# Two-block transformer forward pass over 256 tokens with a hand-planned schedule

A Trainium2 kernel in Tile, and a series of changes to it. Each change is traced through the code, then its result is given.

The kernel runs 256 tokens, with 256 context tokens modulated beside them as further keys and values, through modulation, window pooling, neighbour attention, an MLP, two gated feed-forward layers, two block-causal attentions and a final norm. Large products go through `mm3`, which multiplies high and low F32R parts made by `split` with three matmuls into one PSUM accumulation. `Plan` records the instructions given to it as ops with their dependencies, each `mm3` as one op, and `Plan.order` list-schedules the ops over the five engines. It grants tile slots per tag in rank order, with at most `ooo` tiles of a tag out of order. `nc.emit()` then issues the ops in that planned order under `tc.manual_schedule()`, and a slot returns once the last op on its tile is done.

## The inputs

The reference program's inputs, by name, type and shape:

~~~text
x: float32 [1, 256, 1024]
c: float32 [1, 1024]
ctx: float32 [1, 256, 1024]
c_ctx: float32 [1024]
w_mod: float32 [1, 1024, 6144]
b_mod: float32 [1, 6144]
g_pre_mix: float32 [1, 1024]
g_post_mix: float32 [1, 1024]
g_pre_mlp: float32 [1, 1024]
g_post_mlp: float32 [1, 1024]
w_in: float32 [1, 1024, 2048]
pool_w: float32 [1, 4, 128, 128]
pool_scale: float32 [1, 512]
rpb: float32 [1, 8, 15, 31]
w_out: float32 [1, 1024, 1024]
w_mlp_in: float32 [1, 1024, 4096]
w_mlp_out: float32 [1, 4096, 1024]
ffn1_norm_2: float32 [1, 1024]
ffn1_w_gate_2: float32 [1, 1024, 2816]
ffn1_w_up_2: float32 [1, 1024, 2816]
ffn1_w_down_2: float32 [1, 2816, 1024]
mix_norm_2: float32 [1, 1024]
w_in_2: float32 [1, 1024, 1952]
a_q_norm_2: float32 [1, 64]
a_k_norm_2: float32 [1, 64]
a_rel_bias_2: float32 [1, 8, 257]
b_q_lat_norm_2: float32 [1, 256]
b_w_uq_2: float32 [1, 256, 768]
b_kv_lat_norm_2: float32 [1, 128]
b_w_ukv_2: float32 [1, 128, 1024]
b_q_nope_norm_2: float32 [1, 64]
b_q_rope_norm_2: float32 [1, 32]
b_k_nope_norm_2: float32 [1, 64]
b_k_rope_norm_2: float32 [1, 32]
w_out_2: float32 [1, 1024, 1024]
ffn2_norm_2: float32 [1, 1024]
ffn2_w_gate_2: float32 [1, 1024, 2816]
ffn2_w_up_2: float32 [1, 1024, 2816]
ffn2_w_down_2: float32 [1, 2816, 1024]
final_norm_2: float32 [1, 1024]
~~~

## The kernel

This version passes the check below.

~~~python
from contextlib import ExitStack, contextmanager
import numpy as np
import concourse.bass as bass
import concourse.tile as tile
from concourse import mybir
from concourse._compat import with_exitstack
from concourse.masks import make_identity
F32 = mybir.dt.float32
F32R = mybir.dt.float32r
AF = mybir.ActivationFunctionType
ALU = mybir.AluOpType
AX = mybir.AxisListType
EPS = 1e-6
NU = 16
D = 1024
DFF = 4096
DFF2 = 2816
NEG = -1e30
BIG = 3.0e38
C_SC = 0
C_G1 = 16
C_BSH = 24
C_BSC = 32
C_PS = 40
C_AQ = 44
C_AK = 45
C_LAT = 46
C_BQ = 49
C_BK = 50
C_N = 51
class Plan:
    LAT = 100.0
    class Engine:
        def __init__(self, plan, name, real):
            self.plan, self.name, self.real = plan, name, real
        def __getattr__(self, method):
            return lambda *a, **k: self.plan.add(self, method, a, k)
    def __init__(self, nc):
        self.ops, self.tags, self.tile_tag, self.hist, self.masks = [], {}, {}, {}, {}
        self.open = None
        for name in ("tensor", "vector", "scalar", "gpsimd", "sync"):
            setattr(self, name, Plan.Engine(self, name, getattr(nc, name)))
    def tile(self, pool, shape, dtype, tag, bufs, name, ooo=0):
        t = pool.tile(shape, dtype, tag=tag, bufs=bufs, name=name)
        g = self.tags.setdefault(tag, {"free": [0.0] * bufs, "order": [], "ooo": ooo})
        self.tile_tag[t.tensor.name] = tag
        g["order"].append(t.tensor.name)
        return t
    def region(self, ap):
        key = (ap.tensor.name, tuple(map(tuple, ap.ap)), ap.offset)
        if key not in self.masks:
            size = 1
            for n in ap.tensor.shape[1:]:
                size *= n
            p0, f0 = divmod(ap.offset, size)
            at = np.array([f0])
            for st, n in key[1][1:]:
                at = np.unique((at[:, None] + st * np.arange(n)[None, :]).ravel()) if st else at
            if bass.MemoryType.PSUM in str(ap.space):
                at = np.unique(at // 512)
            m = 0
            for lo, hi in _runs(at):
                m |= ((1 << (hi - lo)) - 1) << lo
            self.masks[key] = (p0, p0 + key[1][0][1], m)
        return self.masks[key]
    def add(self, eng, method, a, k):
        wr = [k["out"] if "out" in k else a[0]] + ([k["accum_out"]] if k.get("accum_out") is not None else [])
        rd = [v for v in list(a) + list(k.values()) if isinstance(v, bass.AP)]
        i = len(self.ops) if self.open is None else self.open
        if i == len(self.ops):
            self.ops.append({"eng": eng.name, "calls": [], "deps": set(), "cost": 0.0, "tiles": set()})
            if self.open is None and self.grouping:
                self.open = i
        op = self.ops[i]
        op["calls"].append((eng.real, method, a, k))
        op["cost"] += self.cost(eng.name, method, wr[0], rd)
        for ap in rd:
            is_w = any(ap is w for w in wr)
            name = ap.tensor.name
            if "DRam" in type(ap.tensor).__name__:
                continue
            op["tiles"].add(name)
            p0, p1, m = self.region(ap)
            keep = []
            for (j, q0, q1, n, w) in self.hist.get(name, []):
                if (w or is_w) and q0 < p1 and p0 < q1 and m & n:
                    if j != i:
                        op["deps"].add(j)
                    if is_w and p0 <= q0 and q1 <= p1 and not (n & ~m):
                        continue
                keep.append((j, q0, q1, n, w))
            if not (keep and keep[-1] == (i, p0, p1, m, is_w)):
                keep.append((i, p0, p1, m, is_w))
            self.hist[name] = keep
    grouping = False
    @contextmanager
    def group(self):
        self.grouping = True
        yield
        self.grouping, self.open = False, None
    def cost(self, eng, method, out, rd):
        n = 1
        for d in out.shape[1:]:
            n *= d
        psum = any(bass.MemoryType.PSUM in str(r.space) for r in rd)
        if eng == "sync":
            return 128 * n * 4 / 370.0
        if eng == "tensor":
            if method == "transpose":
                return 60.0 + 0.4 * n
            if rd[1].dtype == F32R:
                return max(0.4167 * n * (4 if n < 256 else 1), 60.0)
            return max(1.7 * n, 450.0)
        if eng == "vector":
            fast = not psum and method in ("tensor_copy", "tensor_scalar", "memset")
            return 196.0 + n * (0.53 if fast else 1.04)
        if eng == "scalar":
            return 205.0 + n * 0.836
        return 300.0 + n * 2.3
    def order(self):
        ops = self.ops
        n = len(ops)
        succ = [[] for _ in range(n)]
        for i, op in enumerate(ops):
            op["n"] = len(op["deps"])
            for j in op["deps"]:
                succ[j].append(i)
        users, firsts = {}, {}
        for i, op in enumerate(ops):
            for t in op["tiles"]:
                if t in self.tile_tag:
                    users[t] = users.get(t, 0) + 1
                    if users[t] == 1:
                        firsts.setdefault(i, []).append(t)
        for tag, g in self.tags.items():
            g["order"] = [t for ts in firsts.values() for t in ts if self.tile_tag[t] == tag]
            g["rank"] = {t: r for r, t in enumerate(g["order"])}
            g["head"], g["got"] = 0, set()
        held = set()
        new = [[t for t in sorted(op["tiles"], key=lambda t: self.tags[self.tile_tag[t]]["rank"][t] if t in users else 0) if t in users] for op in ops]
        free = {e: 0.0 for e in ("tensor", "vector", "scalar", "gpsimd", "sync")}
        cand = {e: {} for e in free}
        ready = [0.0] * n
        last = {}
        for i, op in enumerate(ops):
            if not op["n"]:
                cand[op["eng"]][i] = 0.0
        out = []
        def slot(i):
            at = 0.0
            need = {}
            for t in new[i]:
                if t not in held:
                    need.setdefault(self.tile_tag[t], []).append(t)
            for tag, ts in need.items():
                g = self.tags[tag]
                if len(g["free"]) < len(ts):
                    return None
                for c, t in enumerate(ts):
                    if g["rank"][t] != g["head"] + c and len(g["got"]) + 1 > g["ooo"]:
                        return None
                at = max(at, sorted(g["free"])[len(ts) - 1])
            return at
        while len(out) < n:
            best = None
            for e, cs in cand.items():
                if not cs:
                    continue
                pick = None
                looked = 0
                for i in sorted(cs):
                    looked += 1
                    if looked > 400:
                        break
                    r = cs[i]
                    if new[i]:
                        s = slot(i)
                        if s is None:
                            continue
                        r = max(r, s)
                    st = max(free[e], r)
                    if pick is None or st < pick[0]:
                        pick = (st, i)
                        if st <= free[e]:
                            break
                if pick and (best is None or pick < best[:2]):
                    best = (pick[0], pick[1], e)
            if best is None:
                for tag, g in self.tags.items():
                    print(tag, len(g["free"]), g["head"], g["order"][g["head"]:g["head"] + 3], sorted(g["got"]), "held", [t for t in g["order"][:g["head"]] if users[t]])
                for e_, cs in cand.items():
                    print(e_, [(i, ops[i]["calls"][0][1], [t for t in ops[i]["tiles"]]) for i in sorted(cs)[:3]])
            assert best is not None, "no op can go on"
            st, i, e = best
            del cand[e][i]
            op = ops[i]
            end = st + op["cost"]
            free[e] = end
            done = end + (2000.0 if e == "sync" else 0.0)
            out.append(i)
            for t in new[i]:
                if t in held:
                    continue
                held.add(t)
                g = self.tags[self.tile_tag[t]]
                g["free"].remove(min(g["free"]))
                g["got"].add(g["rank"][t])
                while g["head"] in g["got"]:
                    g["got"].remove(g["head"])
                    g["head"] += 1
            for t in op["tiles"]:
                if t in users:
                    users[t] -= 1
                    last[t] = max(last.get(t, 0.0), done)
                    if not users[t]:
                        self.tags[self.tile_tag[t]]["free"].append(last[t] + self.LAT)
            for j in succ[i]:
                o = ops[j]
                ready[j] = max(ready[j], done + (0.0 if o["eng"] == e else self.LAT))
                o["n"] -= 1
                if not o["n"]:
                    cand[o["eng"]][j] = ready[j]
        self.end = max(free.values())
        return out
    def emit(self):
        for i in self.order():
            for real, method, a, k in self.ops[i]["calls"]:
                getattr(real, method)(*a, **k)
def _runs(at):
    cut = np.flatnonzero(np.diff(at) != 1) + 1
    for part in np.split(at, cut):
        yield int(part[0]), int(part[-1]) + 1
@with_exitstack
def body(ctx: ExitStack, tc: tile.TileContext, a, out):
    real = tc.nc
    nc = Plan(real)
    const = ctx.enter_context(tc.tile_pool(name="const", bufs=1))
    rawp = ctx.enter_context(tc.tile_pool(name="raw", bufs=1))
    whp = ctx.enter_context(tc.tile_pool(name="wh", bufs=1))
    wlp = ctx.enter_context(tc.tile_pool(name="wl", bufs=1))
    rowp = ctx.enter_context(tc.tile_pool(name="row", bufs=1))
    up = ctx.enter_context(tc.tile_pool(name="u", bufs=1))
    tp = ctx.enter_context(tc.tile_pool(name="t2", bufs=1))
    sp = ctx.enter_context(tc.tile_pool(name="small", bufs=1))
    pacc = ctx.enter_context(tc.tile_pool(name="pacc", bufs=1, space=bass.MemoryType.PSUM))
    pwk = ctx.enter_context(tc.tile_pool(name="pwk", bufs=1, space=bass.MemoryType.PSUM))
    names = {}
    def nm(s):
        names[s] = names.get(s, 0) + 1
        return f"{s}{names[s]}"
    def U(dt=F32):
        return nc.tile(up, [128, 1024], dt, "u", NU, nm("u"))
    def ROW():
        return nc.tile(rowp, [128, 1024], F32, "row", 5, nm("row"))
    def T2(dt=F32):
        return nc.tile(tp, [128, 512], dt, "t", 6, nm("t"), ooo=2)
    def S(n=1):
        return nc.tile(sp, [128, 16], F32, "s", 24, nm("s"), ooo=12)[:, :n]
    def WK():
        return nc.tile(pwk, [128, 512], F32, "wk", 4, nm("wk"), ooo=2)
    def ACC():
        return nc.tile(pacc, [128, 1024], F32, "acc", 2, nm("acc"))
    def slab(src):
        rows, cols = src.shape
        kt = rows // 128
        raw = nc.tile(rawp, [128, 1024], F32, "raw", 4, nm("raw"))[:, :kt * cols]
        nc.sync.dma_start(raw.rearrange("p (k c) -> p k c", k=kt), src.rearrange("(k p) c -> p k c", p=128))
        return raw, kt
    def weights(src):
        raw, kt = slab(src)
        wh = nc.tile(whp, [128, 1024], F32R, "wh", 6, nm("wh"))[:, :raw.shape[1]]
        wl = nc.tile(wlp, [128, 1024], F32R, "wl", 6, nm("wl"))[:, :raw.shape[1]]
        split(wh, wl, raw)
        return wh.rearrange("p (k c) -> p k c", k=kt), wl.rearrange("p (k c) -> p k c", k=kt)
    def slabs(src, rows):
        got = []
        for r in range(0, src.shape[0], rows):
            n = min(rows, src.shape[0] - r)
            wh, wl = weights(src[r:r + n])
            got += [(wh[:, k], wl[:, k]) for k in range(n // 128)]
        return got
    def mm3(o, lh, ll, rh, rl, start, stop):
        with nc.group():
            nc.tensor.matmul(o, lh, rh, start=start, stop=False)
            nc.tensor.matmul(o, lh, rl, start=False, stop=False)
            nc.tensor.matmul(o, ll, rh, start=False, stop=stop)
    def split(hi, lo, src, scale=None):
        if scale is None:
            nc.scalar.activation(hi, src, AF.Copy)
            nc.vector.tensor_tensor(lo, src, hi, op=ALU.subtract)
        else:
            nc.scalar.activation(hi, src, AF.Copy, scale=scale)
            nc.vector.scalar_tensor_tensor(lo, src, scale, hi, op0=ALU.mult, op1=ALU.subtract)
    def rstd_of(src, n_inv_sqrt, junk):
        ms = S()
        nc.scalar.activation(junk, src, AF.Square, scale=n_inv_sqrt, accum_out=ms)
        r = S()
        nc.vector.tensor_scalar(ms, ms, EPS, None, op0=ALU.add)
        nc.gpsimd.tensor_tensor(r, ms, nhalf[:, 0:1], op=ALU.pow)
        return r
    def bcast(t, src):
        nc.sync.dma_start(t, src.unsqueeze(0).to_broadcast([128, src.shape[0]]) if len(src.shape) == 1 else src.to_broadcast([128, src.shape[1]]))
    cols = const.tile([128, C_N], F32, name="cols")
    nc.sync.dma_start(cols, a["cols"])
    ident = const.tile([128, 128], F32, name="ident")
    make_identity(real, ident)
    mask = const.tile([128, 256], F32, name="mask")
    nc.gpsimd.memset(mask, 0.0)
    nc.gpsimd.memset(mask[0:64, 192:256], NEG)
    nhalf = const.tile([128, 16], F32, name="nhalf")
    nc.gpsimd.memset(nhalf, -0.5)
    ones = const.tile([128, 128], F32, name="ones")
    nc.gpsimd.memset(ones, 1.0)
    P = nc.gpsimd
    rtab = const.tile([128, 2, 2, 2, 32], F32, name="rtab")
    x = const.tile([128, 2, 1024], F32, name="x")
    cin = cols[:, C_SC:C_SC + 16]
    e = S(16)
    nc.scalar.activation(e, cin, AF.Exp, scale=-1.0)
    d = S(16)
    nc.vector.tensor_scalar(d, e, 1.0, None, op0=ALU.add)
    scv = const.tile([128, 16], F32, name="scv")
    nc.vector.reciprocal(d, d)
    nc.vector.tensor_tensor(scv, cin, d, op=ALU.mult)
    sch = const.tile([128, 16], F32R, name="sch")
    scl = const.tile([128, 16], F32R, name="scl")
    split(sch, scl, scv)
    wm = a["w_mod"]
    xin = [None, None]
    xnT = [nc.tile(up, [128, 2, 512], F32, "u", NU, nm("xnT")) for _ in range(4)]
    def load_tokens(s, src):
        if s == 0:
            nc.sync.dma_start(x, src.rearrange("(t p) d -> p t d", p=128))
            return [x[:, 0, :], x[:, 1, :]]
        r = []
        for t in range(2):
            c_ = U()
            nc.sync.dma_start(c_, src[t * 128:(t + 1) * 128, :])
            r.append(c_)
        return r
    def norm_tokens(s, tiles):
        for t in range(2):
            xn = U()
            r = rstd_of(tiles[t], 1.0 / 32, xn)
            nc.vector.tensor_scalar(xn, tiles[t], r, None, op0=ALU.mult)
            for b in range(2):
                ps = WK()
                for k in range(4):
                    nc.tensor.transpose(ps[:, k * 128:(k + 1) * 128], xn[:, (b * 4 + k) * 128:(b * 4 + k + 1) * 128], ident)
                for j in range(2):
                    o = xnT[b * 2 + j][:, :, s * 256 + t * 128:s * 256 + (t + 1) * 128]
                    i = ps[:, j * 256:(j + 1) * 256].rearrange("p (k c) -> p k c", k=2)
                    if j == 0:
                        nc.vector.tensor_copy(o, i)
                    else:
                        nc.scalar.activation(o, i, AF.Copy)
    tx = load_tokens(0, a["x"])
    tcx = load_tokens(1, a["ctx"])
    modT = const.tile([128, 2, 8, 2], F32, name="modT")
    def mod_block(which, half):
        c0 = which * 1024 + half * 512
        ps = WK()
        w = slabs(wm[:, c0:c0 + 512], 256)
        for k in range(8):
            mm3(ps[0:2, :], sch[:, 2 * k:2 * k + 2], scl[:, 2 * k:2 * k + 2], *w[k], k == 0, k == 7)
        row = T2()
        nc.vector.tensor_copy(row[0:2, :], ps[0:2, :])
        pt = WK()
        for k in range(4):
            nc.tensor.transpose(pt[:, 2 * k:2 * k + 2], row[0:2, k * 128:(k + 1) * 128], ident[0:2, 0:2])
        o = modT[:, which, half * 4:half * 4 + 4, :]
        b = cols[:, (C_BSH if which == 0 else C_BSC) + half * 4:][:, 0:4].unsqueeze(2).to_broadcast([128, 4, 2])
        nc.vector.tensor_tensor(o, pt[:, 0:8].rearrange("p (k j) -> p k j", k=4), b, op=ALU.add)
        if which == 1:
            g = cols[:, C_G1 + half * 4:C_G1 + half * 4 + 4].unsqueeze(2).to_broadcast([128, 4, 2])
            nc.vector.scalar_tensor_tensor(o, o, 1.0, g, op0=ALU.add, op1=ALU.mult)
    hTh = [nc.tile(up, [128, 2, 512], F32R, "u", NU, nm("hTh")) for _ in range(4)]
    hTl = [nc.tile(up, [128, 2, 512], F32R, "u", NU, nm("hTl")) for _ in range(4)]
    def modulate(half):
        for k in range(half * 4, half * 4 + 4):
            src = xnT[k // 2][:, k % 2, :]
            for s in range(2):
                sl = src[:, s * 256:(s + 1) * 256]
                nc.vector.tensor_scalar(sl, sl, modT[:, 1, k, s:s + 1], modT[:, 0, k, s:s + 1], op0=ALU.mult, op1=ALU.add)
            split(hTh[k // 2][:, k % 2, :], hTl[k // 2][:, k % 2, :], src)
    mod_block(0, 0)
    norm_tokens(0, tx)
    mod_block(1, 0)
    norm_tokens(1, tcx)
    modulate(0)
    mod_block(0, 1)
    mod_block(1, 1)
    modulate(1)
    win = a["w_in"]
    def hh(k):
        return hTh[k // 2][:, k % 2, :], hTl[k // 2][:, k % 2, :]
    uN = [U(F32R), U(F32R)]
    w = slabs(win[:, 0:512], 256)
    ps = [WK(), WK()]
    for k in range(8):
        xh, xl = hh(k)
        for t in range(2):
            ts_ = slice(t * 128, (t + 1) * 128)
            mm3(ps[t], xh[:, ts_], xl[:, ts_], *w[k], k == 0, k == 7)
    for t in range(2):
        split(uN[0][:, t * 512:(t + 1) * 512], uN[1][:, t * 512:(t + 1) * 512], ps[t])
    catT = [U(F32R), None, U(F32R), None]
    inv = U()
    bcast(inv, a["invc"])
    win_t = []
    for t in range(2):
        w32 = nc.tile(rawp, [128, 1024], F32, "raw", 4, nm("raw"))
        nc.sync.dma_start(w32, a["winm"][t * 128:(t + 1) * 128, :])
        wr = U(F32R)
        nc.scalar.activation(wr, w32, AF.Copy)
        win_t.append(wr)
    poolw = nc.tile(rawp, [128, 1024], F32, "raw", 4, nm("raw"))[:, 0:512]
    nc.sync.dma_start(poolw.rearrange("p (g d) -> p g d", g=4), a["pool_w"].rearrange("g p d -> p g d"))
    pwh, pwl = T2(F32R), T2(F32R)
    split(pwh, pwl, poolw)
    dT, dh = U(), U(F32R)
    for g in range(4):
        ps = WK()[:, 0:256]
        gs = slice(g * 256, (g + 1) * 256)
        for t in range(2):
            for i in range(2):
                nc.tensor.matmul(ps, uN[i][:, t * 512 + g * 128:t * 512 + (g + 1) * 128], win_t[t][:, gs], start=t == 0 and i == 0, stop=t == 1 and i == 1)
        nc.vector.tensor_tensor(dT[:, gs], ps, inv[:, gs], op=ALU.mult)
    dl = U(F32R)
    split(dh, dl, dT)
    for g in range(4):
        ps = WK()[:, 0:256]
        gs, fs = slice(g * 256, (g + 1) * 256), slice(g * 128, (g + 1) * 128)
        mm3(ps, pwh[:, fs], pwl[:, fs], dh[:, gs], dl[:, gs], True, True)
        split(catT[0][:, gs], catT[2][:, gs], ps, scale=cols[:, C_PS + g:C_PS + g + 1])
    kT = [U(F32R), U(F32R), U(F32R), U(F32R)]
    w = slabs(win[:, 1024:1536], 256)
    ps = [ACC(), ACC()]
    for k in range(8):
        xh, xl = hh(k)
        wh, wl = w[k]
        for f in range(4):
            fs = slice(f * 128, (f + 1) * 128)
            mm3(ps[f // 2][:, (f % 2) * 512:(f % 2 + 1) * 512], wh[:, fs], wl[:, fs], xh, xl, k == 0, k == 7)
    for i in range(2):
        split(kT[i], kT[2 + i], ps[i])
    qT = [U(F32R), U(F32R)]
    w = slabs(win[:, 512:1024], 256)
    ps = [WK(), WK()]
    for k in range(8):
        xh, xl = hh(k)
        wh, wl = w[k]
        for f in range(4):
            fs = slice(f * 128, (f + 1) * 128)
            mm3(ps[f // 2][:, (f % 2) * 256:(f % 2 + 1) * 256], wh[:, fs], wl[:, fs], xh[:, 0:256], xl[:, 0:256], k == 0 and f % 2 == 0, k == 7 and f % 2 == 1)
    for i in range(2):
        split(qT[0][:, i * 512:(i + 1) * 512], qT[1][:, i * 512:(i + 1) * 512], ps[i], scale=0.125)
    nbt = [const.tile([128, 512], F32, name=f"nbt{i}") for i in range(3)]
    for i in range(3):
        nc.gpsimd.memset(nbt[i][:, 256:512], 0.0)
    n_att = 0
    catT[1], catT[3] = U(F32R), U(F32R)
    def att_P(p, t):
        PTh = nc.tile(up, [128, 4, 2, 128], F32R, "pt", 4, nm("PTh"))
        PTl = nc.tile(up, [128, 4, 2, 128], F32R, "pt", 4, nm("PTl"))
        for j in range(2):
            h = 2 * p + j
            b = nbt[(4 * p + 2 * t + j) % 3]
            nc.sync.dma_start(b[:, 0:256], a["nbias"][h, t * 128:(t + 1) * 128, :])
            r0 = j * 64
            q0 = p * 256 + t * 128
            ps = WK()
            kc = (p % 2) * 512
            mm3(ps, qT[0][r0:r0 + 64, q0:q0 + 128], qT[1][r0:r0 + 64, q0:q0 + 128], kT[p // 2][r0:r0 + 64, kc:kc + 512], kT[2 + p // 2][r0:r0 + 64, kc:kc + 512], True, True)
            s_ = T2()
            nm_ = S()
            nc.vector.tensor_tensor_reduce(s_, ps, b, scale=-1.0, scalar=BIG, op0=ALU.add, op1=ALU.min, accum_out=nm_)
            den = S()
            nc.scalar.activation(s_, s_, AF.Exp, scale=-1.0, bias=nm_, accum_out=den)
            rv = S()
            nc.vector.reciprocal(rv, den)
            nc.vector.tensor_scalar(s_, s_, rv, None, op0=ALU.mult)
            pt = WK()
            for k in range(4):
                nc.tensor.transpose(pt[:, k * 128:(k + 1) * 128], s_[:, k * 128:(k + 1) * 128], ident)
            split(PTh[:, :, j, :], PTl[:, :, j, :], pt.rearrange("p (k c) -> p k c", k=4))
        return PTh, PTl
    def att_O(p, t, PTh, PTl):
        po = WK()
        for k in range(4):
            vs = slice((k % 2) * 512 + p * 128, (k % 2) * 512 + p * 128 + 128)
            mm3(po[:, 0:256], vN[k // 2][:, vs], vN[2 + k // 2][:, vs], PTh[:, k].rearrange("p j c -> p (j c)"), PTl[:, k].rearrange("p j c -> p (j c)"), k == 0, k == 3)
        for j in range(2):
            rs = slice(j * 64, j * 64 + 64)
            cs = slice(p * 256 + t * 128, p * 256 + t * 128 + 128)
            split(catT[1][rs, cs], catT[3][rs, cs], po[rs, j * 128:(j + 1) * 128])
    units = [(p, t) for p in range(4) for t in range(2)]
    ahead = [att_P(*units[0]), att_P(*units[1])]
    vN = [U(F32R), U(F32R), U(F32R), U(F32R)]
    w = slabs(win[:, 1536:2048], 256)
    ps = [ACC(), ACC()]
    for k in range(8):
        xh, xl = hh(k)
        for t in range(4):
            ts_ = slice(t * 128, (t + 1) * 128)
            mm3(ps[t // 2][:, (t % 2) * 512:(t % 2 + 1) * 512], xh[:, ts_], xl[:, ts_], *w[k], k == 0, k == 7)
    for i in range(2):
        split(vN[i], vN[2 + i], ps[i])
    for i in range(8):
        if i + 2 < 8:
            ahead.append(att_P(*units[i + 2]))
        att_O(*units[i], *ahead[i])
    def mod_row(i, grow, plus_one):
        o = ROW()
        bcast(o, a["bm"][i])
        g = None
        if grow is not None:
            g = ROW()
            bcast(g, a["rows"][grow])
        mac = ROW()
        for k in range(8):
            raw = nc.tile(rawp, [128, 1024], F32, "rawm", 2, nm("rawm"))
            nc.sync.dma_start(raw, wm[k * 128:(k + 1) * 128, i * 1024:(i + 1) * 1024])
            if k == 0:
                nc.vector.tensor_scalar(mac, raw, scv[:, 0:1], None, op0=ALU.mult)
            else:
                nc.vector.scalar_tensor_tensor(mac, raw, scv[:, 2 * k:2 * k + 1], mac, op0=ALU.mult, op1=ALU.add)
        for hf in range(2):
            ps = WK()
            cs = slice(hf * 512, hf * 512 + 512)
            nc.tensor.matmul(ps, ones, mac[:, cs], start=True, stop=True)
            nc.vector.tensor_tensor(o[:, cs], ps, o[:, cs], op=ALU.add)
            if plus_one:
                nc.vector.scalar_tensor_tensor(o[:, cs], o[:, cs], 1.0, g[:, cs], op0=ALU.add, op1=ALU.mult)
            elif g is not None:
                nc.vector.tensor_tensor(o[:, cs], o[:, cs], g[:, cs], op=ALU.mult)
        return o
    def gemm_B(accs, lh, ll, w, first, last, tiles=(0, 1)):
        n = len(w)
        steps = [(k, t) for t in tiles for k in range(n)] if last else [(k, t) for k in range(n) for t in tiles]
        for k, t in steps:
            wh, wl = w[k]
            for hf in range(2):
                cs = slice(hf * 512, (hf + 1) * 512)
                mm3(accs[t][:, cs], lh(k, t), ll(k, t), wh[:, cs], wl[:, cs], first and k == 0, last and k == n - 1)
    def add_normed(accs, gt):
        for t in range(2):
            junk = U()
            r = rstd_of(accs[t], 1.0 / 32, junk)
            nc.vector.scalar_tensor_tensor(junk, accs[t], r, gt, op0=ALU.mult, op1=ALU.mult)
            nc.vector.tensor_tensor(x[:, t, :], x[:, t, :], junk, op=ALU.add)
    def prenorm(gain, shift=None):
        xTh = [U(F32R), U(F32R)]
        xTl = [U(F32R), U(F32R)]
        for t in range(2):
            xn = U()
            r = rstd_of(x[:, t, :], 1.0 / 32, xn)
            nc.vector.scalar_tensor_tensor(xn, x[:, t, :], r, gain, op0=ALU.mult, op1=ALU.mult)
            if shift is not None:
                nc.vector.tensor_tensor(xn, xn, shift, op=ALU.add)
            for b in range(2):
                ps = WK()
                for k in range(4):
                    kk = b * 4 + k
                    nc.tensor.transpose(ps[:, k * 128:(k + 1) * 128], xn[:, kk * 128:(kk + 1) * 128], ident)
                cs = slice(t * 128, t * 128 + 128)
                split(xTh[b].rearrange("p (k c) -> p k c", k=4)[:, :, cs], xTl[b].rearrange("p (k c) -> p k c", k=4)[:, :, cs], ps.rearrange("p (k c) -> p k c", k=4))
        return xTh, xTl
    def hidden(xTh, xTl, src, c0):
        ps = WK()
        w = slabs(src[:, c0:c0 + 256], 512)
        for k in range(8):
            wh, wl = w[k]
            cs = slice((k % 4) * 256, (k % 4) * 256 + 256)
            for j in range(2):
                fs = slice(j * 128, (j + 1) * 128)
                mm3(ps[:, j * 256:(j + 1) * 256], wh[:, fs], wl[:, fs], xTh[k // 4][:, cs], xTl[k // 4][:, cs], k == 0 and j == 0, k == 7 and j == 1)
        return ps
    accs = [ACC(), ACC()]
    wo = a["w_out"]
    def cl(i):
        return lambda k, t: catT[i + k // 4][:, (k % 4) * 256 + t * 128:(k % 4) * 256 + t * 128 + 128]
    for g in range(2):
        w = slabs(wo[g * 512:(g + 1) * 512, :], 128)
        gemm_B(accs, lambda k, t: cl(0)(g * 4 + k, t), lambda k, t: cl(2)(g * 4 + k, t), w, g == 0, g == 1)
    gt1 = mod_row(2, 0, False)
    B2 = mod_row(3, None, False)
    A2 = mod_row(4, 1, True)
    add_normed(accs, gt1)
    xTh, xTl = prenorm(A2, B2)
    gt2 = mod_row(5, 2, False)
    accs = [ACC(), ACC()]
    def hsl(H):
        return lambda k, t: H[:, k * 256 + t * 128:k * 256 + t * 128 + 128]
    for g in range(8):
        H32, Hh = U(), U(F32R)
        Hl = U(F32R)
        for f in range(2):
            ps = hidden(xTh, xTl, a["w_mlp_in"], g * 512 + f * 256)
            cs = slice(f * 512, f * 512 + 512)
            r_ = T2()
            nc.scalar.activation(r_, ps, AF.Relu)
            nc.scalar.activation(H32[:, cs], r_, AF.Square)
            split(Hh[:, cs], Hl[:, cs], H32[:, cs])
        w = slabs(a["w_mlp_out"][g * 512:(g + 1) * 512, :], 128)
        gemm_B(accs, hsl(Hh), hsl(Hl), w, g == 0, g == 7)
    add_normed(accs, gt2)
    def gain_row(i):
        g = ROW()
        bcast(g, a["rows"][i])
        return g
    def ffn(gain, wg, wu, wd):
        xTh, xTl = prenorm(gain)
        accs = [ACC(), ACC()]
        ng = (DFF2 + 511) // 512
        for g in range(ng):
            n = min(512, DFF2 - g * 512)
            H32, Hh = U(), U(F32R)
            Hl = U(F32R)
            for f in range(n // 256):
                cs = slice(f * 512, f * 512 + 512)
                pg = hidden(xTh, xTl, wg, g * 512 + f * 256)
                e = T2()
                nc.scalar.activation(e, pg, AF.Silu)
                pu = hidden(xTh, xTl, wu, g * 512 + f * 256)
                nc.vector.tensor_tensor(H32[:, cs], pu, e, op=ALU.mult)
                split(Hh[:, cs], Hl[:, cs], H32[:, cs])
            w = slabs(wd[g * 512:g * 512 + n, :], 128)
            gemm_B(accs, hsl(Hh), hsl(Hl), w, g == 0, g == ng - 1)
        for t in range(2):
            nc.vector.scalar_tensor_tensor(x[:, t, :], accs[t], 0.5, x[:, t, :], op0=ALU.mult, op1=ALU.add)
    ffn(gain_row(3), a["ffn1_w_gate_2"], a["ffn1_w_up_2"], a["ffn1_w_down_2"])
    for i, (cst, gg) in enumerate((("cos", "ropeg"), ("sin", "ropegs"))):
        tb = const.tile([128, 2, 32], F32, name=nm("tb"))
        nc.sync.dma_start(tb, a[cst].rearrange("(t p) d -> p t d", p=128))
        for qk in range(2):
            gb = const.tile([128, 32], F32, name=nm("gb"))
            nc.sync.dma_start(gb, a[gg][qk].unsqueeze(0).to_broadcast([128, 32]))
            P.tensor_tensor(rtab[:, :, i, qk, :], tb, gb.unsqueeze(1).to_broadcast([128, 2, 32]), op=ALU.mult)
    gq = const.tile([128, 2], F32, name="gq")
    nc.vector.tensor_scalar(gq[:, 0:1], cols[:, C_AQ:C_AQ + 1], 0.125, None, op0=ALU.mult)
    nc.vector.tensor_scalar(gq[:, 1:2], cols[:, C_BQ:C_BQ + 1], float(96 ** -0.5), None, op0=ALU.mult)
    xTh, xTl = prenorm(gain_row(4))
    def xl_(xT):
        return lambda k, t: xT[k // 4][:, (k % 4) * 256 + t * 128:(k % 4) * 256 + t * 128 + 128]
    def proj_N(c0, n):
        w = slabs(a["w_in_2"][:, c0:c0 + n], 256)
        ps = [WK(), WK()]
        for k in range(8):
            for t in range(2):
                mm3(ps[t][:, 0:n], xl_(xTh)(k, t), xl_(xTl)(k, t), *w[k], k == 0, k == 7)
        return ps
    pl = proj_N(1536, 416)
    latT = [nc.tile(up, [128, 3, 256], F32R, "u", NU, nm("latT")) for _ in range(2)]
    kpe = const.tile([128, 2, 32], F32, name="kpe")
    def rope(dst, src, t, qk, H):
        C = rtab[:, t, 0, qk, :].unsqueeze(1).to_broadcast([128, H, 32])
        Sn = rtab[:, t, 1, qk, :]
        t1 = nc.tile(tp, [128, H, 32], F32, "rp", 2, nm("rp"))
        for i in range(2):
            nc.vector.tensor_tensor(t1[:, :, i * 16:(i + 1) * 16], src[:, :, (1 - i) * 16:(2 - i) * 16], Sn[:, i * 16:(i + 1) * 16].unsqueeze(1).to_broadcast([128, H, 16]), op=ALU.mult)
        nc.vector.tensor_tensor(src, src, C, op=ALU.mult)
        nc.vector.tensor_tensor(dst, src, t1, op=ALU.add)
    for t in range(2):
        ps = pl[t]
        junk = T2()
        ms = S(3)
        nc.scalar.activation(junk[:, 0:256], ps[:, 0:256], AF.Square, scale=1.0 / 16, accum_out=ms[:, 0:1])
        nc.scalar.activation(junk[:, 256:384], ps[:, 256:384], AF.Square, scale=1.0 / 8, accum_out=ms[:, 1:2])
        nc.scalar.activation(junk[:, 384:416], ps[:, 384:416], AF.Square, scale=1.0 / 4, accum_out=ms[:, 2:3])
        r = S(3)
        nc.vector.tensor_scalar(r[:, 0:1], ms[:, 0:1], EPS, None, op0=ALU.add)
        nc.vector.tensor_scalar(r[:, 1:3], ms[:, 1:3], 0.5, EPS, op0=ALU.mult, op1=ALU.add)
        nc.gpsimd.tensor_tensor(r, r, nhalf[:, 0:3], op=ALU.pow)
        ln = T2()
        nc.vector.tensor_scalar(ln[:, 0:256], ps[:, 0:256], r[:, 0:1], None, op0=ALU.mult)
        nc.vector.tensor_scalar(ln[:, 256:384], ps[:, 256:384], r[:, 1:2], None, op0=ALU.mult)
        nc.vector.tensor_scalar(ln[:, 384:416], ps[:, 384:416], r[:, 2:3], None, op0=ALU.mult)
        rope(kpe[:, t:t + 1, :], ln[:, 384:416].unsqueeze(1), t, 1, 1)
        pt = WK()
        for k in range(3):
            nc.tensor.transpose(pt[:, k * 128:(k + 1) * 128], ln[:, k * 128:(k + 1) * 128], ident)
        lg = T2()
        lg3 = lg[:, 0:384].rearrange("p (k c) -> p k c", k=3)
        nc.vector.tensor_tensor(lg3, pt[:, 0:384].rearrange("p (k c) -> p k c", k=3), cols[:, C_LAT:C_LAT + 3].unsqueeze(2).to_broadcast([128, 3, 128]), op=ALU.mult)
        split(latT[0][:, :, t * 128:(t + 1) * 128], latT[1][:, :, t * 128:(t + 1) * 128], lg3)
    def head_rstd(src, H, dim, sq_scale, junk):
        nc.scalar.activation(junk, src, AF.Square, scale=sq_scale)
        ss = S(H)
        nc.vector.tensor_reduce(ss, junk, axis=AX.X, op=ALU.add)
        r = S(H)
        f = 1.0 / (sq_scale * sq_scale * dim)
        if f == 1.0:
            nc.vector.tensor_scalar(r, ss, EPS, None, op0=ALU.add)
        else:
            nc.vector.tensor_scalar(r, ss, f, EPS, op0=ALU.mult, op1=ALU.add)
        r2 = S(H)
        nc.gpsimd.tensor_tensor(r2, r, nhalf[:, 0:H], op=ALU.pow)
        return r2
    def qk_A(c0, gain):
        pp = proj_N(c0, 512)
        Th, Tl = U(F32R), U(F32R)
        for t in range(2):
            src = pp[t].rearrange("p (h d) -> p h d", h=8)
            qn = T2()
            q3 = qn.rearrange("p (h d) -> p h d", h=8)
            r = head_rstd(src, 8, 64, 0.125, q3)
            nc.vector.tensor_tensor(q3, src, r.unsqueeze(2).to_broadcast([128, 8, 64]), op=ALU.mult)
            pt = WK()
            for p in range(4):
                nc.tensor.transpose(pt[:, p * 128:(p + 1) * 128], qn[:, p * 128:(p + 1) * 128], ident)
            v3 = lambda T_: T_.rearrange("p (k c) -> p k c", k=4)[:, :, t * 128:(t + 1) * 128]
            split(v3(Th), v3(Tl), pt.rearrange("p (k c) -> p k c", k=4), scale=gain)
        return Th, Tl
    qA = qk_A(0, gq[:, 0:1])
    kA = qk_A(512, cols[:, C_AK:C_AK + 1])
    vA = [U(F32R), U(F32R)]
    pv = proj_N(1024, 512)
    for t in range(2):
        split(vA[0][:, t * 512:(t + 1) * 512], vA[1][:, t * 512:(t + 1) * 512], pv[t])
    catT = [U(F32R) for _ in range(4)]
    def block_causal(qk, bias, v, cat):
        for p in range(4):
            PTh = nc.tile(up, [128, 2, 3, 128], F32R, "pt", 4, nm("PTh"))
            PTl = nc.tile(up, [128, 2, 3, 128], F32R, "pt", 4, nm("PTl"))
            for j in range(2):
                h = 2 * p + j
                qh, ql, kh, kl = qk(h)
                ps = WK()
                for t in range(2):
                    ts_ = slice(t * 128, t * 128 + 128)
                    mm3(ps[:, t * 256:(t + 1) * 256], qh[:, ts_], ql[:, ts_], kh, kl, True, True)
                s_ = T2()
                nm_ = S(2)
                den = S(2)
                rv = S(2)
                for t, (o, n) in enumerate(((0, 128), (128, 256))):
                    nc.vector.tensor_tensor_reduce(s_[:, o:o + n], ps[:, t * 256:t * 256 + n], bias(h, t), scale=-1.0, scalar=BIG, op0=ALU.add, op1=ALU.min, accum_out=nm_[:, t:t + 1])
                    nc.scalar.activation(s_[:, o:o + n], s_[:, o:o + n], AF.Exp, scale=-1.0, bias=nm_[:, t:t + 1], accum_out=den[:, t:t + 1])
                nc.vector.reciprocal(rv, den)
                for t, (o, n) in enumerate(((0, 128), (128, 256))):
                    nc.vector.tensor_scalar(s_[:, o:o + n], s_[:, o:o + n], rv[:, t:t + 1], None, op0=ALU.mult)
                pt = WK()
                for k in range(3):
                    nc.tensor.transpose(pt[:, k * 128:(k + 1) * 128], s_[:, k * 128:(k + 1) * 128], ident)
                split(PTh[:, j], PTl[:, j], pt[:, 0:384].rearrange("p (k c) -> p k c", k=3))
            po = WK()
            po4 = po.rearrange("p (j t c) -> p j t c", j=2, t=2)
            vs = slice(p * 128, p * 128 + 128)
            mm3(po4, v[0][:, vs], v[1][:, vs], PTh[:, :, 0:2, :], PTl[:, :, 0:2, :], True, False)
            vs = slice(512 + p * 128, 512 + p * 128 + 128)
            mm3(po4[:, :, 1, :], v[0][:, vs], v[1][:, vs], PTh[:, :, 2, :], PTl[:, :, 2, :], False, True)
            for j in range(2):
                rs = slice(j * 64, j * 64 + 64)
                cs = slice(p * 256, p * 256 + 256)
                split(cat[0][rs, cs], cat[1][rs, cs], po[rs, j * 256:(j + 1) * 256])
    ab = [U(), U(), U()]
    for i in range(3):
        nc.sync.dma_start(ab[i], a["abias"][:, i * 1024:(i + 1) * 1024])
    def qk_of_A(h):
        rs = slice((h % 2) * 64, (h % 2) * 64 + 64)
        cs = slice((h // 2) * 256, (h // 2) * 256 + 256)
        return qA[0][rs, cs], qA[1][rs, cs], kA[0][rs, cs], kA[1][rs, cs]
    def bias_A(h, t):
        if t == 1:
            return ab[h // 4][:, (h % 4) * 256:(h % 4) * 256 + 256]
        return ab[2][:, h * 128:h * 128 + 128]
    block_causal(qk_of_A, bias_A, vA, (catT[0], catT[2]))
    uq = slabs(a["b_w_uq_2"], 128)
    ukv = slabs(a["b_w_ukv_2"], 128)
    qB = [nc.tile(up, [128, 4, 256], F32R, "u", NU, nm("qB")) for _ in range(4)]
    kB = [nc.tile(up, [128, 4, 256], F32R, "u", NU, nm("kB")) for _ in range(4)]
    vB = [U(F32R), U(F32R)]
    def up_B(t, w, ks, n):
        ac = ACC()
        for c0 in range(0, n, 512):
            c1 = min(n, c0 + 512)
            for i, k in enumerate(ks):
                ts_ = slice(t * 128, t * 128 + 128)
                mm3(ac[:, c0:c1], latT[0][:, k, ts_], latT[1][:, k, ts_], w[i][0][:, c0:c1], w[i][1][:, c0:c1], i == 0, i == len(ks) - 1)
        return ac
    def to_T(dst, src, t, gain):
        for b in range(2):
            pt = WK()
            for j in range(4):
                nc.tensor.transpose(pt[0:96, j * 128:(j + 1) * 128], src[:, b * 4 + j, :], ident)
            ts_ = slice(t * 128, t * 128 + 128)
            split(dst[b][0:96, :, ts_], dst[2 + b][0:96, :, ts_], pt[0:96, :].rearrange("p (j c) -> p j c", j=4), scale=gain[0:96])
    for t in range(2):
        ac = up_B(t, uq, (0, 1), 768)
        q3 = ac[:, 0:768].rearrange("p (h d) -> p h d", h=8)
        qf = U()[:, 0:768].rearrange("p (h d) -> p h d", h=8)
        r1 = head_rstd(q3[:, :, 0:64], 8, 64, 0.125, qf[:, :, 0:64])
        r2 = head_rstd(q3[:, :, 64:96], 8, 32, 0.25, qf[:, :, 64:96])
        nc.vector.tensor_tensor(qf[:, :, 0:64], q3[:, :, 0:64], r1.unsqueeze(2).to_broadcast([128, 8, 64]), op=ALU.mult)
        qr = nc.tile(tp, [128, 8, 32], F32, "rp", 2, nm("rp"))
        nc.vector.tensor_tensor(qr, q3[:, :, 64:96], r2.unsqueeze(2).to_broadcast([128, 8, 32]), op=ALU.mult)
        rope(qf[:, :, 64:96], qr, t, 0, 8)
        to_T(qB, qf, t, gq[:, 1:2])
    for t in range(2):
        ac = up_B(t, ukv, (2,), 1024)
        k3 = ac.rearrange("p (h d) -> p h d", h=8)
        kf = U()[:, 0:768].rearrange("p (h d) -> p h d", h=8)
        r1 = head_rstd(k3[:, :, 0:64], 8, 64, 0.125, kf[:, :, 0:64])
        nc.vector.tensor_tensor(kf[:, :, 0:64], k3[:, :, 0:64], r1.unsqueeze(2).to_broadcast([128, 8, 64]), op=ALU.mult)
        P.tensor_copy(kf[:, :, 64:96], kpe[:, t:t + 1, :].to_broadcast([128, 8, 32]))
        v3 = lambda T_: T_[:, t * 512:(t + 1) * 512].rearrange("p (h d) -> p h d", h=8)
        split(v3(vB[0]), v3(vB[1]), k3[:, :, 64:128])
        to_T(kB, kf, t, cols[:, C_BK:C_BK + 1])
    def qk_of_B(h):
        i, j = h // 4, h % 4
        return qB[i][0:96, j, :], qB[2 + i][0:96, j, :], kB[i][0:96, j, :], kB[2 + i][0:96, j, :]
    def bias_B(h, t):
        return mask[:, 128:256] if t == 0 else mask
    accs = [ACC(), ACC()]
    wo = a["w_out_2"]
    def out_half(g):
        w = slabs(wo[g * 512:(g + 1) * 512, :], 128)
        gemm_B(accs, lambda k, t: catT[g][:, (k % 4) * 256 + t * 128:(k % 4) * 256 + t * 128 + 128], lambda k, t: catT[2 + g][:, (k % 4) * 256 + t * 128:(k % 4) * 256 + t * 128 + 128], w, g == 0, g == 1)
    block_causal(qk_of_B, bias_B, vB, (catT[1], catT[3]))
    out_half(0)
    out_half(1)
    for t in range(2):
        nc.vector.tensor_tensor(x[:, t, :], accs[t], x[:, t, :], op=ALU.add)
    ffn(gain_row(5), a["ffn2_w_gate_2"], a["ffn2_w_up_2"], a["ffn2_w_down_2"])
    gf = gain_row(6)
    for t in range(2):
        o = U()
        r = rstd_of(x[:, t, :], 1.0 / 32, o)
        nc.vector.scalar_tensor_tensor(o, x[:, t, :], r, gf, op0=ALU.mult, op1=ALU.mult)
        nc.sync.dma_start(out[t * 128:(t + 1) * 128, :], o)
    with tc.manual_schedule():
        nc.emit()
def _neighbour_index():
    q = np.arange(256)
    qr, qc = q // 64, q % 64
    start = np.clip(qc - 8, 0, 48)
    kr, kc = qr[None, :], qc[None, :]
    inside = (kc >= start[:, None]) & (kc < start[:, None] + 16)
    dr = kr - qr[:, None] + 7
    dc = np.clip(kc - qc[:, None] + 15, 0, 30)
    return inside, dr, dc
def layout(inputs):
    i = {k: np.asarray(v) for k, v in inputs.items()}
    f = np.float32
    arr = {}
    arr["x"] = np.ascontiguousarray(i["x"][0])
    arr["ctx"] = np.ascontiguousarray(i["ctx"][0])
    for n in ("w_mod", "w_in", "pool_w", "w_out", "w_mlp_in", "w_mlp_out", "ffn1_w_gate_2", "ffn1_w_up_2", "ffn1_w_down_2",
              "w_in_2", "b_w_uq_2", "b_w_ukv_2", "w_out_2", "ffn2_w_gate_2", "ffn2_w_up_2", "ffn2_w_down_2"):
        arr[n] = np.ascontiguousarray(i[n][0])
    def col(v):
        return v.reshape(-1, 128).T
    b = i["b_mod"][0].reshape(6, D)
    cols = np.ones((128, C_N), f)
    cols[:, C_SC:C_SC + 16:2] = col(i["c"][0])
    cols[:, C_SC + 1:C_SC + 16:2] = col(i["c_ctx"])
    cols[:, C_G1:C_G1 + 8] = col(i["g_pre_mix"][0])
    cols[:, C_BSH:C_BSH + 8] = col(b[0])
    cols[:, C_BSC:C_BSC + 8] = col(b[1])
    cols[:, C_PS:C_PS + 4] = col(i["pool_scale"][0])
    for j in range(2):
        cols[j * 64:j * 64 + 64, C_AQ] = i["a_q_norm_2"][0]
        cols[j * 64:j * 64 + 64, C_AK] = i["a_k_norm_2"][0]
    cols[:, C_LAT:C_LAT + 2] = col(i["b_q_lat_norm_2"][0])
    cols[:, C_LAT + 2:C_LAT + 3] = col(i["b_kv_lat_norm_2"][0])
    cols[0:64, C_BQ] = i["b_q_nope_norm_2"][0]
    cols[0:64, C_BK] = i["b_k_nope_norm_2"][0]
    arr["cols"] = cols
    arr["bm"] = np.ascontiguousarray(b)
    arr["rows"] = np.stack([i[n][0] for n in ("g_post_mix", "g_pre_mlp", "g_post_mlp", "ffn1_norm_2", "mix_norm_2", "ffn2_norm_2", "final_norm_2")])
    rg = np.stack([i["b_q_rope_norm_2"][0], i["b_k_rope_norm_2"][0]])
    arr["ropeg"] = rg
    arr["ropegs"] = np.concatenate([rg[:, 16:], rg[:, :16]], axis=1)
    t = np.arange(256)
    inv = []
    for w in (2, 4, 8, 16):
        lo = w // 2
        n = np.clip(t + w - lo, 0, 256) - np.clip(t - lo, 0, 256)
        inv.append((1.0 / n).astype(f))
    arr["invc"] = np.concatenate(inv)
    wmat = []
    for w in (2, 4, 8, 16):
        lo = w // 2
        d = t[:, None] - t[None, :]
        m = ((d >= -lo) & (d < w - lo)).astype(f)
        wmat.append(m - np.diag(m.sum(axis=0)))
    arr["winm"] = np.concatenate(wmat, axis=1).astype(f)
    fr = (1.0 / (np.float32(10000.0) ** (np.arange(0, 32, 2, dtype=f) / f(32)))).astype(f)
    ang = np.arange(256, dtype=f)[:, None] * fr[None, :]
    arr["cos"] = np.concatenate([np.cos(ang), np.cos(ang)], axis=1).astype(f)
    arr["sin"] = np.concatenate([-np.sin(ang), np.sin(ang)], axis=1).astype(f)
    inside, dr, dc = _neighbour_index()
    arr["nbias"] = np.where(inside[None], i["rpb"][0][:, dr, dc], f(NEG))
    rel = np.clip(t[:, None] - t[None, :], -128, 128) + 128
    ok = (t[None, :] // 64) <= (t[:, None] // 64)
    full = np.where(ok[None], i["a_rel_bias_2"][0][:, rel], f(NEG))
    arr["abias"] = np.ascontiguousarray(np.concatenate([
        full[:, 128:, :].transpose(1, 0, 2).reshape(128, 2048),
        full[:, :128, :128].transpose(1, 0, 2).reshape(128, 1024)], axis=1))
    return arr
def build(arrays):
    import concourse.bacc as bacc
    nc = bacc.Bacc("TRN2", target_bir_lowering=False, num_devices=1)
    a = {n: nc.dram_tensor(f"in_{n}", v.shape, F32, kind="ExternalInput").ap() for n, v in arrays.items()}
    out = nc.dram_tensor("out_0", (256, D), F32, kind="ExternalOutput").ap()
    with tile.TileContext(nc) as tc:
        body(tc, a, out)
    return nc
def kernel(**inputs):
    from concourse.bass_utils import run_bass_kernel_spmd
    arr = layout(inputs)
    nc = build(arr)
    r = run_bass_kernel_spmd(nc, [{f"in_{n}": v for n, v in arr.items()}], core_ids=[0])
    return r.results[0]["out_0"].reshape(1, 256, D)
~~~

## The check

Each version is built for the chip and then run in the instruction-level simulator with its race detector on. The run must end, and the outputs must be finite and agree with the reference within bounds. A version can fail by a data race (a PSUM bank conflict among them), a semaphore race, a deadlock, NaN or inf, wrong values, a read of memory that it has not written, or a refusal by the build. The simulator fills memory that was never written with NaN and refuses most reads of bytes that still belong to an earlier tile. Tile gives a tile its slot at its first write; tiles of one tag take their slots in the order in which the code first writes them, while other ready work may be reordered; a deadlock over slots is found when the kernel is built.

## Change 1, to the kernel above

~~~diff
--- before.py
+++ after.py
@@ -322,9 +322,6 @@
     scv = const.tile([128, 16], F32, name="scv")
     nc.vector.reciprocal(d, d)
     nc.vector.tensor_tensor(scv, cin, d, op=ALU.mult)
-    sch = const.tile([128, 16], F32R, name="sch")
-    scl = const.tile([128, 16], F32R, name="scl")
-    split(sch, scl, scv)
     wm = a["w_mod"]
     xin = [None, None]
     xnT = [nc.tile(up, [128, 2, 512], F32, "u", NU, nm("xnT")) for _ in range(4)]
@@ -360,9 +357,10 @@
     def mod_block(which, half):
         c0 = which * 1024 + half * 512
         ps = WK()
-        w = slabs(wm[:, c0:c0 + 512], 256)
-        for k in range(8):
-            mm3(ps[0:2, :], sch[:, 2 * k:2 * k + 2], scl[:, 2 * k:2 * k + 2], *w[k], k == 0, k == 7)
+        for k in range(0, 8, 2):
+            raw, _ = slab(wm[k * 128:(k + 2) * 128, c0:c0 + 512])
+            for j in range(2):
+                nc.tensor.matmul(ps[0:2, :], scv[:, 2 * (k + j):2 * (k + j) + 2], raw[:, j * 512:(j + 1) * 512], start=k + j == 0, stop=k + j == 7)
         row = T2()
         nc.vector.tensor_copy(row[0:2, :], ps[0:2, :])
         pt = WK()
~~~

The change drops `sch` and `scl`, and `mod_block` now multiplies the F32 `scv` by F32 `raw` slabs with one matmul per 128 rows instead of `mm3` on split weights. Two things are to be checked: whether each `raw[:, j * 512:(j + 1) * 512]` holds the rows that pair with its `scv` columns, and whether every `raw` slot stays held until its last matmul has read it.

`slab` loads with `src.rearrange("(k p) c -> p k c", p=128)`. For 256 rows and 512 columns `kt` is 2, so columns `j * 512` to `(j + 1) * 512` of `raw` hold rows `(k + j) * 128 + p` of `wm`. `col` puts entry `(k + j) * 128 + p` of the conditioning vector at partition p of column `2 * (k + j)`, with the context vector in the next column. The matmul contracts over p, so the rows pair. With k = 0, 2, 4, 6 there are eight matmuls. Only the first has `start` and only the eighth `stop`, and all 512 columns lie in one bank.

`Plan.add` lists `raw` for three ops, the load and two matmuls, and both matmuls depend on the load. `order` returns the slot only when `users[t]` reaches 0, after the second matmul. Besides the load, those matmuls need only `ps` and the constant `scv`, so four slots keep turning over. `sch` and `scl` have no other reader, while `mod_row` still reads `scv`.

Verdict: it passes the check.

Result: the version passed the check.

## Change 2, to the kernel above

~~~diff
--- before.py
+++ after.py
@@ -136,8 +136,6 @@
             g["order"] = [t for ts in firsts.values() for t in ts if self.tile_tag[t] == tag]
             g["rank"] = {t: r for r, t in enumerate(g["order"])}
             g["head"], g["got"] = 0, set()
-        held = set()
-        new = [[t for t in sorted(op["tiles"], key=lambda t: self.tags[self.tile_tag[t]]["rank"][t] if t in users else 0) if t in users] for op in ops]
         free = {e: 0.0 for e in ("tensor", "vector", "scalar", "gpsimd", "sync")}
         cand = {e: {} for e in free}
         ready = [0.0] * n
@@ -149,9 +147,9 @@
         def slot(i):
             at = 0.0
             need = {}
-            for t in new[i]:
-                if t not in held:
-                    need.setdefault(self.tile_tag[t], []).append(t)
+            for t in firsts.get(i, ()):
+                g = self.tags[self.tile_tag[t]]
+                need.setdefault(self.tile_tag[t], []).append(t)
             for tag, ts in need.items():
                 g = self.tags[tag]
                 if len(g["free"]) < len(ts):
@@ -173,7 +171,7 @@
                     if looked > 400:
                         break
                     r = cs[i]
-                    if new[i]:
+                    if i in firsts:
                         s = slot(i)
                         if s is None:
                             continue
@@ -198,10 +196,7 @@
             free[e] = end
             done = end + (2000.0 if e == "sync" else 0.0)
             out.append(i)
-            for t in new[i]:
-                if t in held:
-                    continue
-                held.add(t)
+            for t in firsts.get(i, ()):
                 g = self.tags[self.tile_tag[t]]
                 g["free"].remove(min(g["free"]))
                 g["got"].add(g["rank"][t])
~~~

The change removes `held` and `new` from `Plan.order`, so a tile's slot is taken only by the op listed in `firsts`. Two things are to be checked: whether no other op on a tile can be emitted before its `firsts` op, and whether the `free`, `head` and `got` records match the slots the pool really hands out in emitted order.

`firsts` lists a tile under the lowest-numbered op on it. In `up_B` an accumulator's columns 0:512 and 512:1024 are written by separate groups. `region` reduces PSUM columns with `at // 512`, so the two share no bit and `add` sets no dependency. For `up_B(t, ukv, (2,), 1024)` at t = 0 the 512:1024 group is not in `firsts`. It asks for no slot and can go before its `firsts` op once `latT` and the slab are ready.

`acc` has two slots, held by the `uq` accumulators of t = 0 and 1. Their first readers fill `qf`, a `u` tile ranked after `catT[0]` and `catT[2]`, which come from `po` of `block_causal(qk_of_A, ...)`. While that softmax occupies vector and scalar, the idle tensor engine takes the uncharged group. In emitted code it needs a third slot. `tc.manual_schedule()` holds the tensor engine to the emitted order, so the attention matmuls behind it wait. No `po`, `catT` or `qf` follows, and both slots stay held. Slabs of `out_half` fill the four `raw` slots unsplit, so the next load waits too.

Verdict: it deadlocks.

Result: the version deadlocked.

~~~text
DeadlockException: Deadlock detected!
Tile acc13_1260 (needed by I-6441, InstMatmult from kernel.py::223) is waiting for a slot of tag 'acc' of pool 'pacc' (bufs=2); all of that tag's slots are held by acc11_1236, acc12_1248.
Tile raw200_1357 (needed by I-6675, InstDMACopy from kernel.py::223) is waiting for a slot of tag 'raw' of pool 'raw' (bufs=4); all of that tag's slots are held by raw196_1345, raw197_1348, raw198_1351, raw199_1354.
If the tiles on a line above must be live at the same time, raise bufs= for their tag or give some of them another tag.
  line 908, in kernel: nc = build(arr)
  line 902, in build: with tile.TileContext(nc) as tc:
~~~

## Change 3, to the kernel above

~~~diff
--- before.py
+++ after.py
@@ -136,8 +136,6 @@
             g["order"] = [t for ts in firsts.values() for t in ts if self.tile_tag[t] == tag]
             g["rank"] = {t: r for r, t in enumerate(g["order"])}
             g["head"], g["got"] = 0, set()
-        held = set()
-        new = [[t for t in sorted(op["tiles"], key=lambda t: self.tags[self.tile_tag[t]]["rank"][t] if t in users else 0) if t in users] for op in ops]
         free = {e: 0.0 for e in ("tensor", "vector", "scalar", "gpsimd", "sync")}
         cand = {e: {} for e in free}
         ready = [0.0] * n
@@ -149,9 +147,9 @@
         def slot(i):
             at = 0.0
             need = {}
-            for t in new[i]:
-                if t not in held:
-                    need.setdefault(self.tile_tag[t], []).append(t)
+            for t in firsts.get(i, ()):
+                g = self.tags[self.tile_tag[t]]
+                need.setdefault(self.tile_tag[t], []).append(t)
             for tag, ts in need.items():
                 g = self.tags[tag]
                 if len(g["free"]) < len(ts):
@@ -173,7 +171,7 @@
                     if looked > 400:
                         break
                     r = cs[i]
-                    if new[i]:
+                    if i in firsts:
                         s = slot(i)
                         if s is None:
                             continue
@@ -198,10 +196,7 @@
             free[e] = end
             done = end + (2000.0 if e == "sync" else 0.0)
             out.append(i)
-            for t in new[i]:
-                if t in held:
-                    continue
-                held.add(t)
+            for t in firsts.get(i, ()):
                 g = self.tags[self.tile_tag[t]]
                 g["free"].remove(min(g["free"]))
                 g["got"].add(g["rank"][t])
@@ -461,8 +456,8 @@
     n_att = 0
     catT[1], catT[3] = U(F32R), U(F32R)
     def att_P(p, t):
-        PTh = nc.tile(up, [128, 4, 2, 128], F32R, "pt", 4, nm("PTh"))
-        PTl = nc.tile(up, [128, 4, 2, 128], F32R, "pt", 4, nm("PTl"))
+        PTh = nc.tile(up, [128, 4, 2, 128], F32R, "pt", 6, nm("PTh"))
+        PTl = nc.tile(up, [128, 4, 2, 128], F32R, "pt", 6, nm("PTl"))
         for j in range(2):
             h = 2 * p + j
             b = nbt[(4 * p + 2 * t + j) % 3]
@@ -519,7 +514,7 @@
             bcast(g, a["rows"][grow])
         mac = ROW()
         for k in range(8):
-            raw = nc.tile(rawp, [128, 1024], F32, "rawm", 2, nm("rawm"))
+            raw = nc.tile(rawp, [128, 1024], F32, "rawm", 3, nm("rawm"))
             nc.sync.dma_start(raw, wm[k * 128:(k + 1) * 128, i * 1024:(i + 1) * 1024])
             if k == 0:
                 nc.vector.tensor_scalar(mac, raw, scv[:, 0:1], None, op0=ALU.mult)
@@ -721,8 +716,8 @@
     catT = [U(F32R) for _ in range(4)]
     def block_causal(qk, bias, v, cat):
         for p in range(4):
-            PTh = nc.tile(up, [128, 2, 3, 128], F32R, "pt", 4, nm("PTh"))
-            PTl = nc.tile(up, [128, 2, 3, 128], F32R, "pt", 4, nm("PTl"))
+            PTh = nc.tile(up, [128, 2, 3, 128], F32R, "pt", 6, nm("PTh"))
+            PTl = nc.tile(up, [128, 2, 3, 128], F32R, "pt", 6, nm("PTl"))
             for j in range(2):
                 h = 2 * p + j
                 qh, ql, kh, kl = qk(h)
~~~

The change makes `Plan.order` take slots only at ops in `firsts`, dropping `held` and `new`, and raises `pt` to six slots in both users and `rawm` to three. Two things are to be checked: whether the enlarged tags fit in SBUF with all other pools, and whether each tile's `firsts` op is emitted before any other op that writes that tile.

Both users of `pt` now ask for 6, so the counts agree. Per partition `const` takes about 18.9 KiB, `raw` 4 × 4 + 3 × 4 = 28, `wh` and `wl` 24 each, `row` 5 × 4 = 20, and `up` 16 × 4 + 6 × 4 = 88. That is 202.9 KiB before the next pool in order, `t2`. The Trainium skill's SBUF page gives about 208 KiB usable of a partition's 224, so some 5 KiB are left. `t2` holds six 2 KiB tiles of tag `t` and two 1 KiB tiles of `rp`, 14 KiB together. It has no place, and the build refuses the kernel.

In `up_B` columns 0:512 and 512:1024 of one accumulator lie in different banks, so `add` orders neither before the other. The second group is not in `firsts` and is never refused for want of a slot, which is a second fault. Slots are handed out when the `with tile.TileContext(nc) as tc:` block is left. The pools are laid out within `body`, so the space is met first.

Verdict: the build refuses it.

Result: the version was refused by the build.

~~~text
ValueError: Not enough space for pool "t2" with 14 kb per partition, max_allocated=0 in MemoryType.SB. There was 4.96875 kb per partition left
  Pool allocated at kernel.py:238
  line 908, in kernel: nc = build(arr)
  line 903, in build: body(tc, a, out)
~~~

## Change 4, to the kernel above

~~~diff
--- before.py
+++ after.py
@@ -149,9 +149,9 @@
         def slot(i):
             at = 0.0
             need = {}
-            for t in new[i]:
-                if t not in held:
-                    need.setdefault(self.tile_tag[t], []).append(t)
+            for t in firsts.get(i, ()):
+                g = self.tags[self.tile_tag[t]]
+                need.setdefault(self.tile_tag[t], []).append(t)
             for tag, ts in need.items():
                 g = self.tags[tag]
                 if len(g["free"]) < len(ts):
@@ -173,7 +173,7 @@
                     if looked > 400:
                         break
                     r = cs[i]
-                    if new[i]:
+                    if i in firsts:
                         s = slot(i)
                         if s is None:
                             continue
@@ -198,10 +198,7 @@
             free[e] = end
             done = end + (2000.0 if e == "sync" else 0.0)
             out.append(i)
-            for t in new[i]:
-                if t in held:
-                    continue
-                held.add(t)
+            for t in firsts.get(i, ()):
                 g = self.tags[self.tile_tag[t]]
                 g["free"].remove(min(g["free"]))
                 g["got"].add(g["rank"][t])
~~~

The change leaves `held` and `new` computed but unread, and has `slot` and the slot bookkeeping of `Plan.order` consult `firsts` alone. Two things are to be checked: whether the slot order planned through `rank` and `head` equals the order of first writes in the emitted code, and whether a tile with several independent writers is always charged a slot before any of them is emitted.

`rank` numbers a tag's tiles by their lowest-numbered op, and `head` moves when that op is emitted. For a `raw` slab this is the load, which every other op on the slab depends on, so plan and code agree. An `acc` tile spans two banks. `region` reduces PSUM columns to `at // 512`, so the groups of `up_B` on columns 0:512 and 512:1024 have no dependency. The real first write can be the second group, while `head` still counts the tile as slotless.

At t = 0 of `up_B(t, ukv, (2,), 1024)` both `acc` slots belong to the `uq` accumulators. The 0:512 group waits in `slot`; the 512:1024 group fails `if i in firsts` and is taken uncharged in a gap of attention A. It needs a third slot of two. The `uq` accumulators' first readers write `qf`, ranked in `u` behind `catT[0]` and `catT[2]`, which need `po`. The matmuls that lead to `po` stand behind the blocked group on the tensor engine. Neither slot returns, `out_half` slabs stay in all four `raw` slots, and the next load stops too.

Verdict: it deadlocks.

Result: the version deadlocked.

~~~text
DeadlockException: Deadlock detected!
Tile acc13_1260 (needed by I-6441, InstMatmult from kernel.py::225) is waiting for a slot of tag 'acc' of pool 'pacc' (bufs=2); all of that tag's slots are held by acc11_1236, acc12_1248.
Tile raw200_1357 (needed by I-6675, InstDMACopy from kernel.py::225) is waiting for a slot of tag 'raw' of pool 'raw' (bufs=4); all of that tag's slots are held by raw196_1345, raw197_1348, raw198_1351, raw199_1354.
If the tiles on a line above must be live at the same time, raise bufs= for their tag or give some of them another tag.
  line 910, in kernel: nc = build(arr)
  line 904, in build: with tile.TileContext(nc) as tc:
~~~

## Change 5, to the kernel above

~~~diff
--- before.py
+++ after.py
@@ -149,9 +149,9 @@
         def slot(i):
             at = 0.0
             need = {}
-            for t in new[i]:
-                if t not in held:
-                    need.setdefault(self.tile_tag[t], []).append(t)
+            for t in firsts.get(i, ()):
+                g = self.tags[self.tile_tag[t]]
+                need.setdefault(self.tile_tag[t], []).append(t)
             for tag, ts in need.items():
                 g = self.tags[tag]
                 if len(g["free"]) < len(ts):
@@ -173,7 +173,7 @@
                     if looked > 400:
                         break
                     r = cs[i]
-                    if new[i]:
+                    if i in firsts:
                         s = slot(i)
                         if s is None:
                             continue
@@ -198,10 +198,7 @@
             free[e] = end
             done = end + (2000.0 if e == "sync" else 0.0)
             out.append(i)
-            for t in new[i]:
-                if t in held:
-                    continue
-                held.add(t)
+            for t in firsts.get(i, ()):
                 g = self.tags[self.tile_tag[t]]
                 g["free"].remove(min(g["free"]))
                 g["got"].add(g["rank"][t])
@@ -461,8 +458,8 @@
     n_att = 0
     catT[1], catT[3] = U(F32R), U(F32R)
     def att_P(p, t):
-        PTh = nc.tile(up, [128, 4, 2, 128], F32R, "pt", 4, nm("PTh"))
-        PTl = nc.tile(up, [128, 4, 2, 128], F32R, "pt", 4, nm("PTl"))
+        PTh = nc.tile(up, [128, 4, 2, 128], F32R, "pt", 6, nm("PTh"))
+        PTl = nc.tile(up, [128, 4, 2, 128], F32R, "pt", 6, nm("PTl"))
         for j in range(2):
             h = 2 * p + j
             b = nbt[(4 * p + 2 * t + j) % 3]
@@ -519,7 +516,7 @@
             bcast(g, a["rows"][grow])
         mac = ROW()
         for k in range(8):
-            raw = nc.tile(rawp, [128, 1024], F32, "rawm", 2, nm("rawm"))
+            raw = nc.tile(rawp, [128, 1024], F32, "rawm", 3, nm("rawm"))
             nc.sync.dma_start(raw, wm[k * 128:(k + 1) * 128, i * 1024:(i + 1) * 1024])
             if k == 0:
                 nc.vector.tensor_scalar(mac, raw, scv[:, 0:1], None, op0=ALU.mult)
@@ -721,8 +718,8 @@
     catT = [U(F32R) for _ in range(4)]
     def block_causal(qk, bias, v, cat):
         for p in range(4):
-            PTh = nc.tile(up, [128, 2, 3, 128], F32R, "pt", 4, nm("PTh"))
-            PTl = nc.tile(up, [128, 2, 3, 128], F32R, "pt", 4, nm("PTl"))
+            PTh = nc.tile(up, [128, 2, 3, 128], F32R, "pt", 6, nm("PTh"))
+            PTl = nc.tile(up, [128, 2, 3, 128], F32R, "pt", 6, nm("PTl"))
             for j in range(2):
                 h = 2 * p + j
                 qh, ql, kh, kl = qk(h)
~~~

The change bases slot accounting in `Plan.order` on `firsts` alone, leaving `held` and `new` unread, and raises `pt` to six slots in both users and `rawm` to three. Two things are to be checked: whether every tile's earliest emitted writer is its `firsts` op, so that planned and real slots agree, and whether the 12 KiB added per partition fits in SBUF.

`up_B` writes columns 0:512 and 512:1024 of one accumulator in separate groups. `region` maps them to different banks, so `add` sets no dependency, and only the first group is in `firsts`. The other skips `slot` and can be emitted while both `acc` slots are held. The earliest writer is therefore not always the `firsts` op, and planned slots can differ from real ones. That fault acts only when slots are handed out, on leaving the `with tile.TileContext(nc) as tc:` block.

The pools are laid out earlier, within `body`. Two more `pt` slots add 8 KiB and one more `rawm` slot 4. In order, `const` takes about 18.9 KiB per partition, `raw` 28, `wh` 24, `wl` 24, `row` 20 and `up` 64 + 24 = 88, together 202.9. The Trainium skill's SBUF page puts the usable part of a partition at about 208 KiB. Some 5 KiB remain, while `t2` needs 6 × 2 + 2 × 1 = 14. It cannot be placed, so the build stops before any slot is handed out.

Verdict: the build refuses it.

Result: the version was refused by the build.

~~~text
ValueError: Not enough space for pool "t2" with 14 kb per partition, max_allocated=0 in MemoryType.SB. There was 4.96875 kb per partition left
  Pool allocated at kernel.py:240
  line 910, in kernel: nc = build(arr)
  line 905, in build: body(tc, a, out)
~~~
